# A change to a kernel

A Trainium2 kernel in raw Bass. Each change is traced through the code before it is run; then its result is given, and at the end why.

## The inputs

From the reference program:

~~~python
D_MODEL = 1024
BATCH = 1
SEQ = 256
DEPTH = 1
NORM_EPS = 1e-6
L2_EPS = 1e-6
ROPE_THETA = 500000.0
NEG_INF = -1e30
GDN_HEADS = 8
GDN_DK = 128
GDN_DV = 128
GDN_CONV = 4
GDN_CHUNK = 64
NSA_HEADS = 8
NSA_GROUPS = 2
NSA_REP = NSA_HEADS // NSA_GROUPS
NSA_DK = 128
NSA_DV = 128
ROT_DIM = NSA_DK // 4
CMP_LEN = 32
CMP_STRIDE = 16
SEL_LEN = 64
SEL_TOPK = 16
WINDOW = 512
Q_BLOCK = 128
SEL_FORCE = 1e4
MEM_LEN = 256
XATTN_HEADS = 4
XATTN_DH = 128
N_EXPERTS = 32
TOP_K = 4
D_EXPERT = D_MODEL
SWIGLU_LIMIT = 7.0
SWIGLU_ALPHA = 1.702
MOE_BLOCK = 256
IN_WIDTHS = (
    GDN_HEADS * GDN_DK,
    GDN_HEADS * GDN_DK,
    GDN_HEADS * GDN_DV,
    GDN_HEADS * GDN_DV,
    GDN_HEADS,
    GDN_HEADS,
    NSA_HEADS * NSA_DK,
    NSA_GROUPS * NSA_DK,
    NSA_GROUPS * NSA_DV,
    NSA_GROUPS * NSA_DK,
    NSA_GROUPS * NSA_DV,
    NSA_GROUPS * NSA_DK,
    NSA_GROUPS * NSA_DV,
    NSA_HEADS * 3,
    D_MODEL,
    D_MODEL,
)
D_IN = sum(IN_WIDTHS)
~~~

The reference program's inputs, by name, type and shape:

~~~text
x: float32 [1, 256, 1024]
mem: float32 [1, 256, 1024]
attn_norm_g: float32 [1, 1024]
w_in: float32 [1, 1024, 8744]
gdn_conv_w: float32 [1, 4, 3072]
gdn_a_log: float32 [1, 8]
gdn_dt_bias: float32 [1, 8]
gdn_norm_g: float32 [1, 128]
cmp_pe_k: float32 [1, 32, 128]
cmp_w1_k: float32 [1, 4096, 128]
cmp_w2_k: float32 [1, 128, 128]
cmp_pe_v: float32 [1, 32, 128]
cmp_w1_v: float32 [1, 4096, 128]
cmp_w2_v: float32 [1, 128, 128]
w_branch_a: float32 [1, 1024, 1024]
w_branch_b: float32 [1, 1024, 1024]
w_mix_out: float32 [1, 1024, 1024]
xattn_norm_g: float32 [1, 1024]
mem_norm_g: float32 [1, 1024]
xattn_w_q: float32 [1, 1024, 512]
xattn_w_kv: float32 [1, 1024, 1024]
xattn_w_o: float32 [1, 512, 1024]
ffn_norm_g: float32 [1, 1024]
router_w: float32 [1, 1024, 32]
router_b: float32 [1, 32]
w_gate_up: float32 [1, 32, 1024, 2048]
b_gate_up: float32 [1, 32, 2048]
w_down: float32 [1, 32, 1024, 1024]
b_down: float32 [1, 32, 1024]
final_norm_g: float32 [1024]
~~~

## The kernel

This version passes the check below. Parts that the changes do not touch are left out, as marked.

~~~python
import math
import numpy as np
import concourse.bass as bass
from concourse import mybir
from contextlib import ExitStack
P = 128
D = 1024
KT = D // P
SEQ = 256
TT = SEQ // P
HEADS = 8
GROUPS = 2
REP = HEADS // GROUPS
DH = 128
CONV = 4
ROT = 32
CMP_LEN, CMP_STRIDE = 32, 16
NCMP = (SEQ - CMP_LEN) // CMP_STRIDE + 1
XH = 4
NE = 32
TOPK = 4
CAP = 64
# ... lines 23 to 29 stand in the diff
C_NQ = C_B + 2 * HEADS
C_KC = C_NQ + D
KV = GROUPS * DH
C_VC, C_KS, C_VS, C_KW, C_VW = (C_KC + KV * i for i in range(1, 6))
C_NG = C_KC + 6 * KV
C_MA = C_NG + 3 * HEADS
C_MB = C_MA + D
# ... lines 37 to 44 left out
SLOT = 256
RING = 4
def constants():
# ... lines 48 to 55 left out
    lv = np.zeros((P, LEVELS * P), np.float32)
# ... lines 57 to 76 left out
    return c, lv, r
def build(nc, a, dbg=None):
    f32, bf16, i32 = mybir.dt.float32, mybir.dt.bfloat16, mybir.dt.int32
    ALU, ACT, AX = mybir.AluOpType, mybir.ActivationFunctionType, mybir.AxisListType
    def cols(w, c0, k=KT, n=SLOT):
        return w[:, c0:c0 + n].rearrange("(k p) n -> p k n", p=P)
    w_in = a["w_in"]
    chunks = [cols(w_in, c) for c in range(0, 4 * D, SLOT)]
# ... lines 85 to 101 stand in the diff
    chunks += [cols(a["w_branch_b"], c) for c in range(0, D, SLOT)]
    N_MIX = len(chunks)
    chunks += [cols(a["w_mix_out"], c) for c in range(0, D, SLOT)]
    N_XQ = len(chunks)
    chunks += [cols(a["xattn_w_q"], c) for c in range(0, XH * DH, SLOT)]
# ... lines 107 to 112 stand in the diff
            return ctx.enter_context(nc.sbuf_tensor(name, shape, dt))
        def sem(name):
            return ctx.enter_context(nc.semaphore(name))
        EXPERT = KT * 2 * D + KT * D
        early = sb("early", [P, EXPERT])
        at = {"early": 0, "mid": 0}
        def part(region, name, *dims, rows=P):
# ... lines 120 to 131 left out
        hT = sb("hT", [P, KT, SEQ])
# ... lines 133 to 135 left out
        big = sb("big", [P, 32, SEQ])
        mb = sb("mb", [P, KT, SEQ])
        xkT = sb("xkT", [P, XH, SEQ])
        xv = sb("xv", [P, TT, XH * DH])
        colsA = sb("colsA", [P, P])
        colsB = sb("colsB", [P, 2 * CMP_LEN + 1])
        bspl = sb("bspl", [3 * NE, 3 * D], bf16)[:, :]
# ... lines 143 to 152 left out
        STAGE = 2 * P + 2 * TT * D
        MT_END = STAGE + KT * SEQ
# ... lines 155 to 157 left out
        mT = E(KT, SEQ)
# ... lines 159 to 180 left out
        oaT = E(HEADS, SEQ)
        at["early"] = 0
        obT = E(HEADS, SEQ)
# ... lines 184 to 187 left out
        blk = E(2, CMP_LEN, GROUPS * NCMP)
        S = [E(REP, SEQ) for _ in range(2)]
        PT = [E(TT, REP, SEQ) for _ in range(2)]
        PcT = E(HEADS, SEQ, rows=NCMP)
        w2 = E(2, DH)
        ccT = E(GROUPS * NCMP)
        vc = E(GROUPS, DH, rows=NCMP)
        s1, s1g = E(2, GROUPS * NCMP), E(2, GROUPS * NCMP)
# ... lines 196 to 199 left out
        yaT, mixT = big[:, 8:16, :], big[:, 16:24, :]
# ... lines 201 to 204 left out
        S2 = [big[:, 8 + 4 * i:12 + 4 * i, :] for i in range(2)]
        PTx = tiles(16, TT, XH, SEQ)
        xqT, xoT = big[:, 24:28, :], big[:, 28:32, :]
        names = """c_in rope_in rows_in x_in mem_in wba_in ab_in w2_in rt_in gbrow_in bias_in fg_in out_out
        cols_tr cols_ok sq_n rinv_n xn_n tr_n hT_n
        ba_mm ba_sig sp_lin sp_exp gc_ok gc_exp tp_ok tp_tr tk_ok pads
        proj_done proj_taken conv_ok sig_ok mul_ok
        lv_in sq_ok ss_mm rinv_g qk_ok bc_mm dd_ok ed_ok tab_ok pre_mm qkm_ok kd_ok vt_mm vb_ok u0_ok qd_ok t0_mm t0_ok lt_ok m1_mm m1_ok c_mm tu_ok
# ... lines 213 to 219 stand in the diff
        s = {n: sem(n) for n in names}
        ring_in = [sem(f"ring_in{i}") for i in range(RING)]
        gu_in = [sem(f"gu_in{k}") for k in range(KT)]
        dn_in = [sem(f"dn_in{k}") for k in range(KT)]
        psum = ctx.enter_context(nc.psum_tensor("psum", [P, 8 * 512], f32))
        PB = [psum[:, 512 * i:512 * (i + 1)] for i in range(8)]
        def flat2(v):
            return v.rearrange("p a b -> p (a b)")
# ... lines 228 to 233 left out
        def rw(slot):
            return ring[:, slot, :].rearrange("p (k n) -> p k n", k=KT)
# ... lines 236 to 244 left out
        hTt = M(4, P)
        ys = M(512)
        bselb = M(CAP)
# ... lines 248 to 256 stand in the diff
        mbf = mb[:, :, :].rearrange("p a b -> p (a b)")
        at["rt"] = 0
        def RT(*dims):
            return part(mbf, "rt", *dims)
        PASSES = SEQ // CAP
        NT = PASSES * NE + 2
        lg, lw, msk, oh, eqm, cand, gate = (RT(TT, NE) for _ in range(7))
# ... lines 264 to 269 left out
        wd = early[:, KT * 2 * D:EXPERT].rearrange("p (k n) -> p k n", k=KT)
# ... lines 271 to 281 left out
        def _(sp):
            sp.dma_start(X[:, :, :], a["x"].rearrange("o (t p) d -> p (o t) d", p=P)).then_inc(s["x_in"], 16)
            sp.dma_start(C[:, :], a["tab"]).then_inc(s["c_in"], 16)
            sp.dma_start(memx, a["mem"].rearrange("o (t p) d -> p (o t) d", p=P)).then_inc(s["mem_in"], 16)
            for n, src in enumerate(chunks):
                if n >= RING:
                    sp.wait_ge(s["proj_done"], n - RING + 1)
                k = src.shape[1]
                dst = ring[:, n % RING, 0:k * src.shape[2]].rearrange("p (k n) -> p k n", k=k)
                sp.dma_start(dst, src).then_inc(ring_in[n % RING], 16)
                if n == RING:
                    sp.dma_start(levels, a["levels"]).then_inc(s["lv_in"], 16)
                    sp.dma_start(R[:, :], a["rope"]).then_inc(s["rope_in"], 16)
                if n == N_VS:
                    sp.wait_ge(s["oa_ok"], 4)
                    sp.dma_start(w2[:, 0, :], a["cmp_w2_k"]).then_inc(s["w2_in"], 16)
                    sp.dma_start(w2[:, 1, :], a["cmp_w2_v"]).then_inc(s["w2_in"], 16)
# ... lines 299 to 315 stand in the diff
                    sp.dma_start(wg[:, k, :], a["w_gate_up"][bass.ds(e, 1), k * P:(k + 1) * P, :].rearrange("o p n -> (o p) n")).then_inc(gu_in[k], 16)
                for k in range(KT):
                    sp.wait_ge(s["dn_used"], n * KT + (k + 1 - KT))
                    sp.dma_start(wd[:, k, :], a["w_down"][bass.ds(e, 1), k * P:(k + 1) * P, :].rearrange("o p n -> (o p) n")).then_inc(dn_in[k], 16)
            with sp.Fori(1, NE) as e:
                expert(e, e)
            sp.wait_ge(s["pass_ok"], 1)
            many = sp.value_load(npass[0:1, 0:1], min_val=0, max_val=SEQ)
# ... lines 324 to 327 left out
            sp.wait_ge(s["fin_ok"], 1)
            sp.dma_start(a["out"].rearrange("o (t p) d -> p (o t) d", p=P), X[:, :, :]).then_inc(s["out_out"], 16)
            if dbg:
                for name, ap in dbg(scope):
                    sp.dma_start(a["dbg_" + name], ap).then_inc(s["out_out"], 16)
                sp.wait_ge(s["out_out"], 16 * (1 + len(dbg(scope))))
            else:
                sp.wait_ge(s["out_out"], 16)
        @block.tensor
        def _(pe):
            def mm(out, lhsT, rhs, start=True, stop=True):
                return pe.matmul(out, lhsT, rhs, start=start, stop=stop)
# ... lines 340 to 342 left out
            def norm_T(n):
                src = x3n if n == 3 else Xn if n < 2 else x2n
# ... lines 345 to 364 left out
            def chunk(slot, nth, turn, src, tok=False, tiles=2, half=None, kt=KT):
                bank = PB[slot % 2]
                if half in (None, 0):
                    pe.wait_ge(ring_in[slot], nth)
                    pe.wait_ge(s["proj_taken"], turn)
# ... lines 370 to 378 left out
                if half in (None, 1):
                    last.then_inc(s["proj_done"], 1)
            def chunk_n(n, src, **kw):
                chunk(n % RING, 16 * (n // RING + 1), n + 1, src, **kw)
            with pe.Fori(0, 3) as it:
                for j in range(RING):
                    chunk(j, 16 * it + 16, 4 * it + (j + 1), hT)
            norm_T(1)
            pe.wait_ge(s["tp_ok"], 1)
            pe.wait_ge(s["hT_n"], 8)
            for q in range(4):
                for t in range(TT):
# ... lines 391 to 406 stand in the diff
                if i >= 2:
                    pe.wait_ge(s["rinv_g"], i - 1)
                mm(PB[4 + i % 2], ones, flat2(sq[i % 2])).then_inc(s["ss_mm"], 1)
# ... lines 410 to 416 stand in the diff
                        pe.wait_ge(s["qk_ok"], HEADS)
                        pe.wait_ge(s["rinv_g"], HEADS)
                    elif b >= 2:
                        pe.wait_ge(s["oa_ok"], b - 1)
                    for h in range(2):
                        for t in range(TT):
                            m, k, q = slice((2 * h + t) * P, (2 * h + t + 1) * P), HEADS + 2 * b + h, 2 * b + h
                            f = slice(t * P, (t + 1) * P)
# ... lines 425 to 434 left out
            def after(b, part):
                B = b % 2
                if part == 0:
                    pe.wait_ge(s["tu_ok"], 6 * b + 6)
# ... lines 439 to 466 left out
                else:
                    pe.wait_ge(s["sqo_ok"], b + 1)
                    mm(PB[7], ones, flat2(sqo)).then_inc(s["so_mm"], 1)
            def side(b, gap):
                if b and gap < 5:
                    after(b - 1, gap)
# ... lines 473 to 488 stand in the diff
                    if lv > 1:
                        pe.wait_ge(s["tu_ok"], 6 * b + lv - 1)
                    for m in range(4):
# ... lines 492 to 498 stand in the diff
                            mm(PB[3][:, m * P:(m + 1) * P], Um[B][:, m, :], M1s[:, m, :])
                    for m in range(4):
# ... lines 501 to 547 stand in the diff
                    pe.wait_ge(s["ct_ok"], r - 1)
                for i in range(2):
# ... lines 550 to 555 stand in the diff
                st = steps[i]
                w = st["n"] * P
                if i >= 2:
                    pe.wait_ge(s["sc_read"], i - 1)
                for h in range(REP):
                    o = 2 * (i % 2) * 512 + h * w
                    last = mm(psum[:, 1024 + o:1024 + o + w], st["q"](h), st["k"](h)[:, 0:w])
                last.then_inc(s["sc_mm"], 1)
            def turned(i):
                st = steps[i]
# ... lines 566 to 571 stand in the diff
                last.then_inc(s["tp_mm"], 1)
            scores(0)
            for g in range(GROUPS):
                for j in range(4):
# ... lines 576 to 600 stand in the diff
            pe.wait_ge(s["hT_n"], 12)
            for n in range(N_XQ, N_XO):
                chunk_n(n, hT)
            pe.wait_ge(s["proj_taken"], N_XO + 2)
# ... lines 605 to 615 left out
            pe.wait_ge(s["pv_ok"], 6)
# ... lines 617 to 650 left out
            def down(t, e):
# ... lines 652 to 658 left out
                for k in range(KT):
                    pe.wait_ge(dn_in[k], 32 * t + 16 * (e + 1))
# ... lines 661 to 688 left out
            pe.wait_ge(s["prep_ok"], 1)
# ... lines 690 to 697 left out
        def _(act):
            def fn(out, in_, f=ACT.Copy, **kw):
                return act.activation(out, in_, f, **kw)
            def norm(n, src, junk):
                for t in range(TT):
                    fn(junk[:, t, :], src[:, t, :], ACT.Square, accum_out=stat[:, n, 0, t:t + 1])
                act.drain()
# ... lines 705 to 707 left out
                act.drain()
                fn(stat[:, n, 2, :], stat[:, n, 1, :], ACT.Exp, scale=-0.5).then_inc(s["rinv_n"], 1)
            act.sem_inc(s["proj_taken"], 2)
# ... lines 711 to 715 left out
            fn(gates[:, :, :], PB[7][:, 0:TT * 3 * HEADS].rearrange("p (t n) -> p t n", t=TT), ACT.Sigmoid).then_inc(s["ba_sig"], 1)
# ... lines 717 to 720 left out
            act.drain()
# ... lines 722 to 729 left out
            with act.Fori(0, 3) as it:
                for j in range(RING):
                    act.wait_ge(s["proj_done"], 4 * it + (j + 1))
                    act.wait_ge(s["conv_ok"], 4 * it + (j + 1))
                    fn(raw[:, j % 2, :, CONV - 1:], PB[j % 2].rearrange("p (a b) -> p a b", b=SEQ)).then_inc(s["proj_taken"], 1)
                    act.wait_ge(s["conv_ok"], 4 * it + (j + 3))
                    fn(csg[:, j % 2, :], cy[:, j % 2, :], ACT.Sigmoid).then_inc(s["sig_ok"], 1)
            act.preload_act_table_set("natural_log_exp_and_others")
# ... lines 738 to 750 stand in the diff
                    act.wait_ge(s["qk_ok"], i - 1)
                fn(flat2(lnr[i % 2]), PB[4 + i % 2], ACT.Ln, bias=eps)
                act.drain()
                fn(lnr[i % 2], lnr[i % 2], ACT.Exp, scale=-0.5).then_inc(s["rinv_g"], 1)
# ... lines 755 to 762 stand in the diff
                    fn(flat2(u), PB[5]).then_inc(s["u_ok"], 1)
                elif part == 1:
                    act.wait_ge(s["s_mm"], b + 1)
                    fn(flat2(S1), PB[7][:, 0:SEQ]).then_inc(s["s_ok"], 1)
                elif part == 3:
                    act.wait_ge(s["o_mm"], b + 1)
                    fn(flat2(sqo), PB[5], ACT.Square).then_inc(s["sqo_ok"], 1)
                elif part == 4:
                    act.wait_ge(s["so_mm"], b + 1)
# ... lines 772 to 822 stand in the diff
                w = st["n"] * P
                for h in range(REP):
# ... lines 825 to 833 left out
            for g in range(GROUPS):
                for j in range(4):
# ... lines 836 to 850 stand in the diff
                act.wait_ge(s["proj_done"], n + 1)
                i = 2 * (n - N_XQ)
                fn(xqT[:, i:i + 2, :].rearrange("p a b -> p (a b)"), PB[n % 2]).then_inc(s["proj_taken"], 1)
# ... lines 854 to 857 left out
            for h in range(0, XH, 2):
                act.wait_ge(s["pv_mm"], 5 + h // 2)
                fn(xoT[:, h:h + 2, :].rearrange("p a b -> p (a b)"), PB[h // 2]).then_inc(s["pv_ok"], 1)
            act.wait_ge(s["proj_taken"], N_END + 2)
# ... lines 862 to 864 left out
            def experts(t):
                act.wait_ge(s["pgt_mm"], t + 1)
                fn(PGT.rearrange("p a b c -> p (a b c)"), PB[2]).then_inc(s["pgt_ok"], 1)
                for e in range(2):
                    act.wait_ge(s["act_g"], 2 * t + (e + 1))
                    fn(sg, gg, ACT.Sigmoid, scale=ALPHA).then_inc(s["act_s"], 1)
# ... lines 871 to 885 left out
        def _(dve):
            dr = dve.drain
            def tt(out, a0, a1, op):
                return dve.tensor_tensor(out, a0, a1, op)
# ... lines 890 to 902 left out
            def norm_out(n, dst):
                for b in range(4):
                    dve.wait_ge(s["tr_n"], 4 * n + b + 1)
                    gcol = {0: gain(0), 1: gain(2), 2: gain(1), 3: gain(3)}[n]
                    tt(dst[:, 2 * b:2 * b + 2, :], PB[2 + b].rearrange("p (a b) -> p a b", b=SEQ), bc(gcol[:, 2 * b:2 * b + 2], SEQ), ALU.mult).then_inc(s["hT_n"], 1)
# ... lines 908 to 934 left out
            with dve.Fori(0, 3) as it:
                for j in range(RING):
                    dve.wait_ge(s["proj_taken"], 4 * it + (j + 3))
# ... lines 938 to 953 left out
            for i in range(HEADS):
# ... lines 955 to 962 left out
                if i < 4:
                    stt(f, f, SCALE, flat2(lnr[i % 2]), ALU.mult, ALU.mult).then_inc(s["qk_ok"], 1)
                else:
                    tt(f, f, flat2(lnr[i % 2]), ALU.mult).then_inc(s["qk_ok"], 1)
# ... lines 967 to 969 left out
                tt(flat2(EDB[:, i, :, :]), flat2(EDm[:, i, :, :]), PB[2 + i % 2][:, SEQ:2 * SEQ], ALU.mult).then_inc(s["tab_ok"], 1)
            def before(b, part):
                B = b % 2
                e = slice(2 * b, 2 * b + 2)
                if part == 0:
                    dve.wait_ge(s["pre_mm"], b + 1)
                    tt(flat2(AT[B]), EDB[:, e, :, :].rearrange("p a b c -> p (a b c)"), PB[5], ALU.mult)
                    tt(flat2(QKm[B]), EDm[:, e, :, :].rearrange("p a b c -> p (a b c)"), PB[6], ALU.mult).then_inc(s["qkm_ok"], 1)
# ... lines 978 to 991 left out
                elif part == 3:
                    dr()
                    tt(Um[B], mid(ident, 4), dd, ALU.subtract).then_inc(s["u0_ok"], 1)
                elif part == 4:
                    tt(qd[B], cT[:, e, P:SEQ], eG[:, e, :], ALU.mult).then_inc(s["qd_ok"], 1)
            def after(b, part):
                if part == 0:
                    dve.wait_ge(s["u_mm"], b + 1)
                    dve.tensor_copy(flat2(wT), PB[6][:, 0:SEQ]).then_inc(s["w_ok"], 1)
                elif part == 2:
                    dve.wait_ge(s["ws_mm"], b + 1)
                    tt(vn, u[:, 1:4:2, :], PB[6][:, 0:SEQ].rearrange("p (a b) -> p a b", b=P), ALU.subtract).then_inc(s["vn_ok"], 1)
                elif part == 4:
                    dve.wait_ge(s["lno_ok"], b + 1)
                    tt(flat2(oaT[:, 2 * b:2 * b + 2, :]), flat2(lno), PB[5], ALU.mult).then_inc(s["oa_ok"], 1)
# ... lines 1007 to 1009 left out
            for b in range(HEADS // 2):
                B = b % 2
                for lv in range(1, LEVELS):
                    for half in range(2):
                        gap = 2 * lv - 2 + half
                        if half:
                            dve.wait_ge(s["c_mm"], 6 * b + lv)
                            if lv < LEVELS - 1:
                                tt(flat2(Tm), flat2(Tm), PB[3], ALU.subtract)
                            tt(flat2(Um[B]), flat2(Um[B]), PB[4], ALU.subtract).then_inc(s["tu_ok"], 1)
                        if b and gap < 5:
                            after(b - 1, gap)
                        if b < 3 and gap >= 7:
# ... lines 1023 to 1029 stand in the diff
                    for half in range(2):
                        l = slice(half * CMP_STRIDE, (half + 1) * CMP_STRIDE)
                        pe_cols = colsB[:, CMP_LEN * v + half * CMP_STRIDE:CMP_LEN * v + (half + 1) * CMP_STRIDE]
                        last = tt(blk[:, v, l, g * NCMP:(g + 1) * NCMP], win[:, :, half:half + NCMP], bc(pe_cols, NCMP), ALU.add)
                last.then_inc(s["blk_ok"], 1)
            dve.wait_ge(s["zsig"], 1)
            tt(zs, zs, big[:, 0:8, :], ALU.mult)
            dr()
# ... lines 1038 to 1044 stand in the diff
            for r in range(6):
                i = 8 + 2 * r if r < 4 else 20 + 2 * (r - 4)
                src = big[0:ROT, i:i + 2, :]
                dst = qr[0:ROT, 2 * r:2 * r + 2, :] if r < 4 else src
                dve.wait_ge(s["rope_mm"], r + 1)
                tt(rt1, src, mid(cos, 2), ALU.mult)
                tt(rt2, PB[2 + r % 2][0:ROT, :].rearrange("p (a b) -> p a b", b=SEQ), mid(sin, 2), ALU.mult)
                dr()
                tt(dst, rt1, rt2, ALU.add).then_inc(s["rope_ok"], 1)
# ... lines 1054 to 1063 left out
            tt(sc2, sc2, bc(r1, NCMP), ALU.subtract).then_inc(s["cs_max"], 1)
# ... lines 1065 to 1077 left out
            tt(sc2, sc2, bc(r2, NCMP), ALU.mult).then_inc(s["cs_ok"], 1)
            def maxima(i):
# ... lines 1080 to 1085 left out
                src = psum[:, o:o + REP * w].rearrange("p (a b) -> p a b", b=w)
                dst = st["S"][:, :, 0:w]
                if i < 8:
                    m = C[:, K_CAUSAL - (n - 1) * P:K_CAUSAL + P]
                    stt(dst, src, SCALE, mid(m, REP), ALU.mult, ALU.add).then_inc(s["sc_read"], 1)
                else:
                    ts(dst, src, SCALE, ALU.mult).then_inc(s["sc_read"], 1)
# ... lines 1093 to 1096 left out
            def weights(i):
                st = steps[i]
                dst = st["S"][:, :, 0:st["n"] * P]
# ... lines 1100 to 1102 left out
                dr()
                if st["gate"] is not None:
                    tt(r, r, st["gate"][:, :, 0], ALU.mult)
                    dr()
                tt(dst, dst, bc(r, st["n"] * P), ALU.mult).then_inc(s["pn_ok"], 1)
            maxima(0)
            for i in range(8):
# ... lines 1110 to 1120 stand in the diff
                    v = X[:, :, (n - n0) * SLOT:(n - n0 + 1) * SLOT]
                    tt(v, v, PB[n % 2].rearrange("p (a b) -> p a b", b=SLOT), ALU.add).then_inc(s["proj_taken"], 1)
            residual(N_MIX, N_XQ)
            scale_rows(2, X, x2n)
            norm_out(2, hT)
# ... lines 1126 to 1154 left out
            tt(lw, lg, bc(m1, NE), ALU.subtract).then_inc(s["lg_sub"], 1)
            dr().then_inc(s["lg_ok"], 1)
# ... lines 1157 to 1232 left out
            dr().then_inc(s["fin_acc"], 1)
# ... lines 1234 to 1239 left out
        def _(pool):
            def tt(out, a0, a1, op=ALU.mult):
                return pool.tensor_tensor(out, a0, a1, op)
# ... lines 1243 to 1249 left out
            pool.dma_start(w_ba, cols(w_in, C_B, n=2 * HEADS)).then_inc(s["wba_in"], 16)
            pool.dma_start(w_ng, cols(w_in, C_NG, n=3 * HEADS)).then_inc(s["wba_in"], 16)
# ... lines 1252 to 1259 left out
            pool.drain()
            for i in range(HEADS):
# ... lines 1262 to 1264 left out
                tt(flat2(sq[i % 2]), f, f).then_inc(s["sq_ok"], 1)
            pool.wait_ge(s["lv_in"], 16)
            for b in range(HEADS // 2):
                pool.wait_ge(s["u0_ok"], b + 1)
                for lv in range(1, LEVELS):
                    if lv > 1 or b:
                        pool.wait_ge(s["m1_mm"], 6 * b + lv - 1)
# ... lines 1272 to 1291 stand in the diff
          "b_gate_up", "w_down", "b_down"]
_ROWS = ("attn_norm_g", "xattn_norm_g", "mem_norm_g", "ffn_norm_g", "gdn_a_log", "gdn_dt_bias", "gdn_norm_g", "router_b")
def kernel(**inputs):
# ... lines 1295 to 1307 left out
~~~

## The check

Each version is built for the chip and then run in the instruction-level simulator with its race detector on. The run must end, and the outputs must be finite and agree with the reference within bounds. A version can fail by a data race, a semaphore race, a deadlock, NaN or inf, wrong values, a read of memory that it has not written, or a refusal by the build. The simulator fills memory that was never written with NaN and refuses most reads of bytes that still belong to an earlier tile. The race detector takes semaphore waits and drains, with what follows from them, as order. Queue order serves between TensorE's matmuls and transposes, except in the row-tile case below; on another engine it does not order a compute instruction's write after an earlier compute instruction's read, whatever the distance. It also counts as data races, when nothing orders them, two engines on one PSUM bank and 32-partition quadrant, reads included; two matmuls from different row tiles of one tiling mode into one bank and quadrant; and two Pool instructions in which different Q7 cores both read or both write the same 16 partitions, the cores being counted from each operand's start partition. A wait on an engine's compute instruction covers its earlier compute instructions. Most reads of SBUF or PSUM bytes last written under another tensor's name are refused, padding included.

## Change 1, to the kernel above

~~~diff
--- before.py
+++ after.py
@@ -23,7 +23,6 @@
 EPS = 1e-6
 NEG = -1e30
 LIMIT, ALPHA = 7.0, 1.702
-FILL = (3, 5)
 LEVELS = 7
 SCALE = DH ** -0.5
 C_B = 4 * D
@@ -85,17 +84,16 @@
     chunks += [cols(w_in, C_NQ + c) for c in range(0, D, SLOT)]
     chunks += [cols(w_in, c) for c in (C_KC, C_VC, C_KS, C_KW)]
     chunks += [cols(w_in, C_MA + c) for c in range(0, D, SLOT)]
-    N_LOOP = len(chunks)
-    N_MB = len(chunks)
-    chunks += [cols(w_in, C_MB + c) for c in range(0, D, SLOT)]
+    N_XKV = len(chunks)
+    chunks += [cols(a["xattn_w_kv"], c) for c in range(0, 2 * XH * DH, SLOT)]
     N_VS = len(chunks)
     chunks += [cols(w_in, c) for c in (C_VS, C_VW)]
-    N_XKV = len(chunks)
-    chunks += [cols(a["xattn_w_kv"], c) for c in range(0, 2 * XH * DH, SLOT)]
     N_W1 = len(chunks)
     for w in (a["cmp_w1_k"], a["cmp_w1_v"]):
         v = w.rearrange("(l d) f -> d l f", d=DH)
         chunks += [v[:, l:l + CMP_LEN // 2, :] for l in (0, CMP_LEN // 2)]
+    N_MB = len(chunks)
+    chunks += [cols(w_in, C_MB + c) for c in range(0, D, SLOT)]
     N_BA = len(chunks)
     chunks += [cols(a["w_branch_a"], c) for c in range(0, D, SLOT)]
     N_BB = len(chunks)
@@ -107,6 +105,21 @@
     N_XO = len(chunks)
     chunks += [cols(a["xattn_w_o"], c) for c in range(0, D, SLOT)]
     N_END = len(chunks)
+    N_Z = 4 * D // SLOT - 4
+    fillers = [*range(N_Z, N_VS), *range(N_MB, N_BB)]
+    PRODUCTS = 2 * KT
+    table_goal = [8 * (i + 1) for i in range(HEADS)]
+    first_goal = [table_goal[-1] + 6, table_goal[-1] + 12]
+    start_goal = [first_goal[1] + 50 * b + 2 for b in range(HEADS // 2)]
+    gap_goal = [[start_goal[b] + 8 * (g // 2) + (3, 8)[g % 2] for g in range(2 * LEVELS - 2)] for b in range(HEADS // 2)]
+    tail_goal = [gap_goal[-1][-1] + 6 * (i + 1) for i in range(5)]
+    delta_goal = PRODUCTS * (N_VS - N_Z)
+    w1_goal, w2_goal = delta_goal + 4, delta_goal + 8
+    rope_goal = [w2_goal + 2 * (i + 1) for i in range(6)]
+    cs_goal = rope_goal[-1] + 20
+    ct_goal = [cs_goal + 2 * (i + 1) for i in range(4)]
+    step_goal = [[ct_goal[-1] + 9 * i + 5, ct_goal[-1] + 9 * i + 9] for i in range(8)]
+    all_goal = PRODUCTS * len(fillers)
     ctx = ExitStack()
     with ctx:
         def sb(name, shape, dt=f32):
@@ -213,7 +226,7 @@
         u_mm u_ok w_ok s_mm s_ok ws_mm vn_ok o_mm sqo_ok so_mm lno_ok oa_ok
         blk_ok w1_act w2_mm w2_ok qcopy rope_mm rope_ok
         sc_mm sc_read mx_ok ex_ok pn_ok tp_mm tp_taken cs_mm cs_max cs_exp cs_ok ct_mm ct_ok pv_mm pv_ok
-        zsig z_ok mixed
+        zsig z_ok mb_ok mixed
         lg_mm lg_sub lg_exp lg_ok rk_mm pass_ok prep_ok
         pg_ok gat_mm xg_ok pgt_mm pgt_ok gu_taken act_g act_s h_ok ht_mm ht_ok y_ok scat acc_ok gu_used dn_used
         bsel_ok fin_acc fin_r fin_ok""".split()
@@ -248,9 +261,8 @@
         assert at["mid"] <= 32 * SEQ
         rflat = ring[:, :, :].rearrange("p a b -> p (a b)")
         B3 = 3 * NE
-        DN0 = KT * 2 * D
-        btmp = early[0:B3, DN0:DN0 + 3 * D]
-        bmid = early[0:B3, DN0 + 3 * D:DN0 + 3 * D + 3 * D // 2].bitcast(bf16)
+        bt0 = MT_END + 2 * TT * KV
+        btmp, bmid = early[0:B3, bt0:bt0 + D], early[0:B3, bt0 + D:bt0 + D + D // 2].bitcast(bf16)
         fgb = rflat[:, 0:D]
         bselv = bselb.bitcast(bf16)
         rb = small[0:1, 0:NE]
@@ -299,17 +311,14 @@
                     sp.dma_start(w_rt[:, :, :], a["router_w"].rearrange("(k p) n -> p k n", p=P)).then_inc(s["rt_in"], 16)
                     sp.dma_start(rb, a["router_b"]).then_inc(s["rt_in"], 16)
             sp.wait_ge(s["pv_ok"], 4)
-            sp.wait_ge(s["mixed"], 1)
-            for i in range(3):
-                sp.dma_start(btmp[i * NE:(i + 1) * NE, 0:2 * D], a["b_gate_up"]).then_inc(s["bias_in"], 16)
-                sp.dma_start(btmp[i * NE:(i + 1) * NE, 2 * D:3 * D], a["b_down"]).then_inc(s["bias_in"], 16)
+            sp.wait_ge(s["prep_ok"], 1)
+            sp.wait_ge(s["mixed"], 4)
             for k in range(KT):
                 sp.dma_start(wg[:, k, :], a["w_gate_up"][0, k * P:(k + 1) * P, :]).then_inc(gu_in[k], 16)
+            for k in range(KT):
+                sp.dma_start(wd[:, k, :], a["w_down"][0, k * P:(k + 1) * P, :]).then_inc(dn_in[k], 16)
             sp.wait_ge(s["proj_done"], N_END)
             sp.dma_start(fgb, a["final_norm_g"].rearrange("(o d) -> o d", o=1).to_broadcast([P, D])).then_inc(s["fg_in"], 16)
-            sp.wait_ge(s["prep_ok"], 1)
-            for k in range(KT):
-                sp.dma_start(wd[:, k, :], a["w_down"][0, k * P:(k + 1) * P, :]).then_inc(dn_in[k], 16)
             def expert(n, e):
                 for k in range(KT):
                     sp.wait_ge(s["gu_used"], n * KT + (k + 1 - KT))
@@ -391,16 +400,24 @@
                     last = tr(PB[6][:, (q * TT + t) * HEADS:(q * TT + t + 1) * HEADS], TP[:, q, t * P:(t + 1) * P])
             last.then_inc(s["tp_tr"], 1)
             filled = [0]
-            def fill(count):
-                for j in range(filled[0], min(filled[0] + count, 2 * KT * (N_LOOP - 12))):
-                    n, i, k = 12 + j // (2 * KT), j // KT % 2, j % KT
+            def fill(goal):
+                goal = min(goal, all_goal)
+                for j in range(filled[0], goal):
+                    n, i, k = fillers[j // PRODUCTS], j // KT % 2, j % KT
                     if (i, k) == (0, 0):
                         pe.wait_ge(ring_in[n % RING], 16 * (n // RING + 1))
                         pe.wait_ge(s["proj_taken"], n + 1)
-                    last = mm(PB[n % 2][:, i * SEQ:(i + 1) * SEQ], rw(n % RING)[:, k, i * P:(i + 1) * P], hT[:, k, :], k == 0, k == KT - 1)
+                        if n == N_BA:
+                            pe.wait_ge(s["z_ok"], 1)
+                    out = PB[n % 2][:, i * SEQ:(i + 1) * SEQ]
+                    src = mT if N_XKV <= n < N_VS else oaT if n >= N_BA else hT
+                    if N_XKV + 2 <= n < N_VS:
+                        last = mm(out, src[:, k, i * P:(i + 1) * P], rw(n % RING)[:, k, :], k == 0, k == KT - 1)
+                    else:
+                        last = mm(out, rw(n % RING)[:, k, i * P:(i + 1) * P], src[:, k, :], k == 0, k == KT - 1)
                     if (i, k) == (1, KT - 1):
                         last.then_inc(s["proj_done"], 1)
-                filled[0] += count
+                filled[0] = max(filled[0], goal)
             pe.wait_ge(s["gbrow_in"], 16 * HEADS)
             for i in range(HEADS):
                 pe.wait_ge(s["sq_ok"], i + 1)
@@ -410,7 +427,7 @@
                 if i >= 2:
                     pe.wait_ge(s["tab_ok"], i - 1)
                 mm(PB[2 + i % 2], C[0:1, K_ONES:K_ONES + P], GBrow[0:1, i, :]).then_inc(s["bc_mm"], 1)
-                fill(8)
+                fill(table_goal[i])
             def before(b, part):
                 if part == 0:
                     if b == 0:
@@ -473,16 +490,16 @@
                 if b < 3 and gap in (6, 8):
                     before(b + 1, (gap - 6) // 2)
             before(0, 0)
-            fill(6)
+            fill(first_goal[0])
             before(0, 1)
-            fill(6)
+            fill(first_goal[1])
             for b in range(HEADS // 2):
                 B = b % 2
                 pe.wait_ge(s["u0_ok"], b + 1)
                 for m in range(4):
                     last = tr(PB[2][:, m * P:(m + 1) * P], Um[B][:, m, :])
                 last.then_inc(s["t0_mm"], 1)
-                fill(2)
+                fill(start_goal[b])
                 pe.wait_ge(s["t0_ok"], b + 1)
                 for lv in range(1, LEVELS):
                     pe.wait_ge(s["lt_ok"], 6 * b + lv)
@@ -492,7 +509,7 @@
                         last = mm(PB[2][:, m * P:(m + 1) * P], LT[:, m, :], Tm[:, m, :])
                     last.then_inc(s["m1_mm"], 1)
                     side(b, 2 * lv - 2)
-                    fill(FILL[0])
+                    fill(gap_goal[b][2 * lv - 2])
                     pe.wait_ge(s["m1_ok"], 6 * b + lv)
                     if lv < LEVELS - 1:
                         for m in range(4):
@@ -501,47 +518,47 @@
                         last = mm(PB[4][:, m * P:(m + 1) * P], M1s[:, m, :], Um[B][:, m, :])
                     last.then_inc(s["c_mm"], 1)
                     side(b, 2 * lv - 1)
-                    fill(FILL[1])
+                    fill(gap_goal[b][2 * lv - 1])
             for part in range(5):
                 after(3, part)
-                fill(3)
-            fill(16 * N_LOOP)
-            for n in range(N_MB, N_VS):
-                chunk_n(n, hT)
-            for n in range(N_VS, N_XKV):
+                fill(tail_goal[part])
+            fill(delta_goal)
+            for n in range(N_VS, N_W1):
                 chunk_n(n, hT, tok=True)
-            for n in range(N_XKV, N_W1):
-                chunk_n(n, mT, tok=n >= N_XKV + 2)
+            pe.wait_ge(s["oa_ok"], 4)
+            pe.wait_ge(s["tu_ok"], 6 * 4)
             for v in range(2):
+                pe.wait_ge(s["blk_ok"], v + 1)
                 for l in range(CMP_LEN):
                     n = N_W1 + 2 * v + l // 16
                     if l % 16 == 0:
                         pe.wait_ge(ring_in[n % RING], 16 * (n // RING + 1))
-                        if l == 0:
-                            pe.wait_ge(s["proj_taken"], n + 1)
-                            pe.wait_ge(s["blk_ok"], v + 1)
                     w = ring[:, n % RING, (l % 16) * P:(l % 16 + 1) * P]
-                    last = mm(PB[v][:, 0:GROUPS * NCMP], w, blk[:, v, l, :], l == 0, l == CMP_LEN - 1)
+                    last = mm(PB[4 + v][:, 0:GROUPS * NCMP], w, blk[:, v, l, :], l == 0, l == CMP_LEN - 1)
                     if l % 16 == 15:
                         last.then_inc(s["proj_done"], 1)
+            fill(w1_goal)
             pe.wait_ge(s["w1_act"], 2)
             pe.wait_ge(s["w2_in"], 32)
-            mm(PB[0][:, 0:GROUPS * NCMP], w2[:, 0, :], s1[:, 0, :])
+            mm(PB[4][:, 0:GROUPS * NCMP], w2[:, 0, :], s1[:, 0, :])
             for g in range(GROUPS):
-                last = mm(PB[0][0:NCMP, 64 + g * DH:64 + (g + 1) * DH], s1[:, 1, g * NCMP:(g + 1) * NCMP], w2[:, 1, :])
+                last = mm(PB[4][0:NCMP, 64 + g * DH:64 + (g + 1) * DH], s1[:, 1, g * NCMP:(g + 1) * NCMP], w2[:, 1, :])
             last.then_inc(s["w2_mm"], 1)
+            fill(w2_goal)
             pe.wait_ge(s["rope_in"], 16)
             for r in range(6):
                 if r >= 2:
                     pe.wait_ge(s["rope_ok"], r - 1)
                 src = big[0:ROT, 8 + 2 * r:10 + 2 * r, :] if r < 4 else big[0:ROT, 20 + 2 * (r - 4):22 + 2 * (r - 4), :]
                 mm(PB[2 + r % 2][0:ROT, :], R[:, R_ROT:R_ROT + ROT], src.rearrange("p a b -> p (a b)")).then_inc(s["rope_mm"], 1)
+                fill(rope_goal[r])
             pe.wait_ge(s["w2_ok"], 1)
             for t in range(TT):
                 for h in range(HEADS):
                     g = h // REP
                     last = mm(PB[4][:, (t * HEADS + h) * 16:(t * HEADS + h) * 16 + NCMP], big[:, 8 + h, t * P:(t + 1) * P], ccT[:, g * NCMP:(g + 1) * NCMP])
             last.then_inc(s["cs_mm"], 1)
+            fill(cs_goal)
             pe.wait_ge(s["cs_ok"], 1)
             for r in range(4):
                 if r >= 2:
@@ -550,6 +567,7 @@
                     for t in range(TT):
                         last = tr(PB[6 + r % 2][0:NCMP, i * SEQ + t * P:i * SEQ + (t + 1) * P], sc[:, t, 2 * r + i, :])
                 last.then_inc(s["ct_mm"], 1)
+                fill(ct_goal[r])
             pe.wait_ge(s["ct_ok"], 4)
             pe.wait_ge(s["rope_ok"], 6)
             def scores(i):
@@ -566,6 +584,8 @@
                 pe.wait_ge(s["pn_ok"], i + 1)
                 if i:
                     pe.wait_ge(s["tp_taken"], i)
+                if i == 4:
+                    pe.wait_ge(s["pv_ok"], 2)
                 for kt in range(st["n"]):
                     for h in range(REP):
                         last = tr(PB[6 + kt][:, h * P:(h + 1) * P], st["S"][:, h, kt * P:(kt + 1) * P])
@@ -576,25 +596,23 @@
                     i = 4 * g + j
                     if i < 7:
                         scores(i + 1)
+                    fill(step_goal[i][0])
                     turned(i)
+                    fill(step_goal[i][1])
                 pe.wait_ge(s["tp_taken"], 4 * g + 4)
-                if g:
-                    pe.wait_ge(s["pv_ok"], 2)
                 for h in range(REP):
-                    o = PB[h // 2][:, (h % 2) * SEQ:(h % 2 + 1) * SEQ]
+                    o = PB[6 + h // 2][:, (h % 2) * SEQ:(h % 2 + 1) * SEQ]
                     mm(o, vc[:, g, :], PcT[:, g * REP + h, :], True, False)
                     for br in range(2):
                         mm(o, vtok[:, br, 0, g * DH:(g + 1) * DH], PT[br][:, 0, h, :], False, False)
                         last = mm(o[:, P:SEQ], vtok[:, br, 1, g * DH:(g + 1) * DH], PT[br][:, 1, h, P:SEQ], False, br == 1)
                     if h % 2:
                         last.then_inc(s["pv_mm"], 1)
+            fill(all_goal)
             pe.wait_ge(s["pv_ok"], 4)
-            pe.wait_ge(s["z_ok"], 1)
-            for n in range(N_BA, N_BB):
-                chunk_n(n, oaT)
             for n in range(N_BB, N_MIX):
                 chunk_n(n, obT)
-            pe.wait_ge(s["mixed"], 1)
+            pe.wait_ge(s["mixed"], 4)
             for n in range(N_MIX, N_XQ):
                 chunk_n(n, mixT, tok=True)
             norm_T(2)
@@ -738,13 +756,28 @@
             act.wait_ge(s["mem_in"], 16)
             act.wait_ge(s["tr_n"], 4)
             norm(1, memx, Xn)
-            taken = iter(range(12, N_LOOP))
-            def out(count=1):
-                for _ in range(count):
-                    n = next(taken, None)
-                    if n is not None:
-                        act.wait_ge(s["proj_done"], n + 1)
-                        fn(flat2(big[:, 2 * (n - 12):2 * (n - 12) + 2, :]), PB[n % 2]).then_inc(s["proj_taken"], 1)
+            drained = [0]
+            def out(goal):
+                while PRODUCTS * (drained[0] + 1) <= min(goal, all_goal):
+                    n = fillers[drained[0]]
+                    act.wait_ge(s["proj_done"], n + 1)
+                    if n < N_XKV:
+                        i = 2 * (n - N_Z)
+                        fn(flat2(big[:, i:i + 2, :]), PB[n % 2]).then_inc(s["proj_taken"], 1)
+                    elif n < N_XKV + 2:
+                        act.wait_ge(s["qd_ok"], 4)
+                        i = 2 * (n - N_XKV)
+                        fn(flat2(xkT[:, i:i + 2, :]), PB[n % 2]).then_inc(s["proj_taken"], 1)
+                    elif n < N_VS:
+                        i = SLOT * (n - N_XKV - 2)
+                        fn(xv[:, :, i:i + SLOT], PB[n % 2].rearrange("p (a b) -> p a b", b=SLOT)).then_inc(s["proj_taken"], 1)
+                    elif n < N_BA:
+                        i = 2 * (n - N_MB)
+                        fn(flat2(mb[:, i:i + 2, :]), PB[n % 2]).then_inc(s["proj_taken"], 1)
+                    else:
+                        i = 2 * (n - N_BA)
+                        fn(flat2(yaT[:, i:i + 2, :]), PB[n % 2]).then_inc(s["proj_taken"], 1)
+                    drained[0] += 1
             for i in range(HEADS):
                 act.wait_ge(s["ss_mm"], i + 1)
                 if i >= 2:
@@ -755,8 +788,7 @@
                 act.wait_ge(s["dd_ok"], i + 1)
                 fn(EDm[:, i, :, :], ddh[i % 2], ACT.Exp)
                 fn(eG[:, i, :], PB[2 + i % 2][:, P:SEQ], ACT.Exp).then_inc(s["ed_ok"], 1)
-                if i % 2:
-                    out()
+                out(table_goal[i])
             def after(b, part):
                 if part == 0:
                     act.wait_ge(s["u_mm"], b + 1)
@@ -772,51 +804,45 @@
                     fn(flat2(lno), PB[7], ACT.Ln, scale=1.0 / DH, bias=eps)
                     act.drain()
                     fn(lno, lno, ACT.Exp, scale=-0.5).then_inc(s["lno_ok"], 1)
+            out(first_goal[1])
             for b in range(HEADS // 2):
                 act.wait_ge(s["t0_mm"], b + 1)
                 fn(flat2(Tm), PB[2]).then_inc(s["t0_ok"], 1)
+                out(start_goal[b])
                 for lv in range(1, LEVELS):
                     act.wait_ge(s["m1_mm"], 6 * b + lv)
                     fn(flat2(M1s), PB[2]).then_inc(s["m1_ok"], 1)
                     if b and 2 * lv - 2 < 5:
                         after(b - 1, 2 * lv - 2)
-                    if lv % 2 == 0:
-                        out()
+                    out(gap_goal[b][2 * lv - 2])
                     if b and 2 * lv - 1 < 5:
                         after(b - 1, 2 * lv - 1)
+                    out(gap_goal[b][2 * lv - 1])
             for part in range(5):
                 after(3, part)
-            out(N_LOOP)
+                out(tail_goal[part])
+            out(delta_goal)
             act.preload_act_table(ACT.Sigmoid)
-            for n in range(N_MB, N_VS):
-                act.wait_ge(s["proj_done"], n + 1)
-                i = 2 * (n - N_MB)
-                fn(mb[:, i:i + 2, :].rearrange("p a b -> p (a b)"), PB[n % 2], ACT.Sigmoid).then_inc(s["proj_taken"], 1)
-            fn(big[:, 24:32, :], big[:, 24:32, :], ACT.Sigmoid)
             act.wait_ge(s["oa_ok"], 4)
             fn(zs, big[:, 0:8, :], ACT.Sigmoid).then_inc(s["zsig"], 1)
-            for n in range(N_VS, N_XKV):
+            for n in range(N_VS, N_W1):
                 act.wait_ge(s["proj_done"], n + 1)
                 fn(vtok[:, n - N_VS, :, :].rearrange("p a b -> p (a b)"), PB[n % 2]).then_inc(s["proj_taken"], 1)
-            for n in range(N_XKV, N_W1):
-                act.wait_ge(s["proj_done"], n + 1)
-                i = n - N_XKV
-                if i < 2:
-                    fn(xkT[:, 2 * i:2 * i + 2, :].rearrange("p a b -> p (a b)"), PB[n % 2]).then_inc(s["proj_taken"], 1)
-                else:
-                    fn(xv[:, :, (i - 2) * SLOT:(i - 1) * SLOT], PB[n % 2].rearrange("p (a b) -> p a b", b=SLOT)).then_inc(s["proj_taken"], 1)
+            fn(big[:, 24:32, :], big[:, 24:32, :], ACT.Sigmoid)
             for v in range(2):
                 act.wait_ge(s["proj_done"], N_W1 + 2 * v + 2)
-                fn(s1g[:, v, :], PB[v][:, 0:GROUPS * NCMP], ACT.Sigmoid).then_inc(s["proj_taken"], 2)
+                fn(s1g[:, v, :], PB[4 + v][:, 0:GROUPS * NCMP], ACT.Sigmoid).then_inc(s["proj_taken"], 2)
             act.preload_act_table_set("natural_log_exp_and_others")
             act.wait_ge(s["w2_mm"], 1)
-            fn(ccT, PB[0][:, 0:GROUPS * NCMP])
-            fn(vc, PB[0][0:NCMP, 64:64 + KV].rearrange("p (a b) -> p a b", b=DH)).then_inc(s["w2_ok"], 1)
+            fn(ccT, PB[4][:, 0:GROUPS * NCMP])
+            fn(vc, PB[4][0:NCMP, 64:64 + KV].rearrange("p (a b) -> p a b", b=DH)).then_inc(s["w2_ok"], 1)
+            out(cs_goal)
             act.wait_ge(s["cs_max"], 1)
             fn(sc, sc, ACT.Exp).then_inc(s["cs_exp"], 1)
             for r in range(4):
                 act.wait_ge(s["ct_mm"], r + 1)
                 fn(PcT[:, 2 * r:2 * r + 2, :].rearrange("p a b -> p (a b)"), PB[6 + r % 2][0:NCMP, :]).then_inc(s["ct_ok"], 1)
+                out(ct_goal[r])
             def exps(i):
                 st = steps[i]
                 act.wait_ge(s["mx_ok"], i + 1)
@@ -836,15 +862,16 @@
                     i = 4 * g + j
                     if i < 7:
                         exps(i + 1)
+                    out(step_goal[i][0])
                     turned(i)
+                    out(step_goal[i][1])
                 for h in range(0, REP, 2):
                     act.wait_ge(s["pv_mm"], 2 * g + h // 2 + 1)
-                    fn(obT[:, g * REP + h:g * REP + h + 2, :].rearrange("p a b -> p (a b)"), PB[h // 2]).then_inc(s["pv_ok"], 1)
-            for n in range(N_BA, N_MIX):
-                act.wait_ge(s["proj_done"], n + 1)
-                i = 2 * ((n - N_BA) % 4)
-                dst = yaT if n < N_BB else mixT
-                fn(dst[:, i:i + 2, :].rearrange("p a b -> p (a b)"), PB[n % 2]).then_inc(s["proj_taken"], 1)
+                    fn(obT[:, g * REP + h:g * REP + h + 2, :].rearrange("p a b -> p (a b)"), PB[6 + h // 2]).then_inc(s["pv_ok"], 1)
+            out(all_goal)
+            act.preload_act_table(ACT.Sigmoid)
+            fn(mb[:, :, :], mb[:, :, :], ACT.Sigmoid).then_inc(s["mb_ok"], 1)
+            act.preload_act_table_set("natural_log_exp_and_others")
             act.wait_ge(s["proj_taken"], N_XQ + 2)
             norm(2, X, x2n)
             for n in range(N_XQ, N_XO):
@@ -1023,7 +1050,7 @@
                             before(b + 1, gap - 7)
             for part in range(5):
                 after(3, part)
-            dve.wait_ge(s["proj_taken"], N_LOOP + 2)
+            dve.wait_ge(s["proj_taken"], N_XKV + 2)
             for v in range(2):
                 for g in range(GROUPS):
                     win = big[:, 16 + 2 * v + g, :].rearrange("p (m b) -> p b m", b=CMP_STRIDE)
@@ -1038,7 +1065,7 @@
             stt(flat2(oaT), flat2(oaT), colsB[:, 2 * CMP_LEN:2 * CMP_LEN + 1], flat2(zs), ALU.mult, ALU.mult).then_inc(s["z_ok"], 1)
             for v in range(2):
                 dve.wait_ge(s["proj_taken"], N_W1 + 2 * v + 4)
-                tt(s1[:, v, :], s1g[:, v, :], PB[v][:, 0:GROUPS * NCMP], ALU.mult).then_inc(s["w1_act"], 1)
+                tt(s1[:, v, :], s1g[:, v, :], PB[4 + v][:, 0:GROUPS * NCMP], ALU.mult).then_inc(s["w1_act"], 1)
             dve.wait_ge(s["qcopy"], 1)
             dve.wait_ge(s["rope_in"], 16)
             cos, sin = R[:, R_COS:R_COS + SEQ], R[:, R_SIN:R_SIN + SEQ]
@@ -1110,11 +1137,15 @@
                 if i < 7:
                     maxima(i + 1)
                 weights(i)
-            dve.wait_ge(s["proj_taken"], N_MIX + 2)
+            dve.wait_ge(s["mb_ok"], 1)
             tt(yaT, yaT, big[:, 24:32, :], ALU.mult)
-            tt(mixT, mixT, mb[:, :, :], ALU.mult)
-            dr()
-            tt(mixT, mixT, yaT, ALU.add).then_inc(s["mixed"], 1)
+            dve.wait_ge(s["proj_taken"], N_BB + 2)
+            for n in range(N_BB, N_MIX):
+                f = slice(2 * (n - N_BB), 2 * (n - N_BB) + 2)
+                dve.wait_ge(s["proj_done"], n + 1)
+                tt(flat2(mixT[:, f, :]), flat2(mb[:, f, :]), PB[n % 2], ALU.mult).then_inc(s["proj_taken"], 1)
+                dr()
+                tt(mixT[:, f, :], mixT[:, f, :], yaT[:, f, :], ALU.add).then_inc(s["mixed"], 1)
             def residual(n0, n1):
                 for n in range(n0, n1):
                     dve.wait_ge(s["proj_done"], n + 1)
@@ -1272,20 +1303,28 @@
                     m = levels[:, lv * P:(lv + 1) * P]
                     tt(LT, AT[b % 2], m.unsqueeze(1).to_broadcast([P, 4, P])).then_inc(s["lt_ok"], 1)
             pool.wait_ge(s["oa_ok"], 4)
-            pool.wait_ge(s["proj_taken"], N_LOOP + 2)
+            pool.wait_ge(s["proj_taken"], N_XKV + 2)
             pool.tensor_copy(qr, big[:, 8:16, :]).then_inc(s["qcopy"], 1)
-            pool.wait_ge(s["bias_in"], 16 * 6)
-            pool.tensor_copy(bspl, btmp)
-            pool.drain()
-            tt(btmp, btmp, bspl, ALU.subtract)
-            pool.drain()
-            pool.tensor_copy(bmid, btmp)
-            pool.drain()
-            tt(btmp, btmp, bmid, ALU.subtract)
-            pool.drain()
-            pool.tensor_copy(bspl[NE:2 * NE, :], bmid[NE:2 * NE, :])
-            pool.drain()
-            pool.tensor_copy(bspl[2 * NE:3 * NE, :], btmp[2 * NE:3 * NE, :]).then_inc(s["prep_ok"], 1)
+            pool.wait_ge(s["w1_act"], 2)
+            for c in range(3):
+                src = a["b_gate_up"][:, c * D:(c + 1) * D] if c < 2 else a["b_down"]
+                bs = bspl[:, c * D:(c + 1) * D]
+                for i in range(3):
+                    pool.dma_start(btmp[i * NE:(i + 1) * NE, :], src).then_inc(s["bias_in"], 16)
+                pool.wait_ge(s["bias_in"], 48 * (c + 1))
+                pool.tensor_copy(bs, btmp)
+                pool.drain()
+                tt(btmp, btmp, bs, ALU.subtract)
+                pool.drain()
+                pool.tensor_copy(bmid, btmp)
+                pool.drain()
+                tt(btmp, btmp, bmid, ALU.subtract)
+                pool.drain()
+                pool.tensor_copy(bs[NE:2 * NE, :], bmid[NE:2 * NE, :])
+                pool.drain()
+                pool.tensor_copy(bs[2 * NE:3 * NE, :], btmp[2 * NE:3 * NE, :])
+                pool.drain()
+            pool.drain().then_inc(s["prep_ok"], 1)
 _DEPTH = ["attn_norm_g", "w_in", "gdn_conv_w", "gdn_a_log", "gdn_dt_bias", "gdn_norm_g", "cmp_pe_k", "cmp_w1_k",
           "cmp_w2_k", "cmp_pe_v", "cmp_w1_v", "cmp_w2_v", "w_branch_a", "w_branch_b", "w_mix_out", "xattn_norm_g",
           "mem_norm_g", "xattn_w_q", "xattn_w_kv", "xattn_w_o", "ffn_norm_g", "router_w", "router_b", "w_gate_up",
~~~

### Trace

1. Hunks, in order.
 - `FILL` goes. Chunk order becomes 0..27 `w_in`, 28..31 `xattn_w_kv`, 32..33 VS/VW, 34..37 W1, 38..41 MB, 42..45 BA, 46..49 BB, 50..53 MIX, 54..55 XQ, 56..59 XO.
 - Goal tables are added. `mb_ok` is added.
 - `btmp`/`bmid` move from column 16384 of `early` to `bt0` = 6400+1024 = 7424, ending at 8960.
 - SP loses the bias loads and waits for `prep_ok` and `mixed` 4 before `wg` and `wd`.
 - PE: `fill(goal)` covers chunks 12..31 and 38..45. W1 and W2 move to PB[4]/PB[5], PV to PB[6]/PB[7].
 - ACT: `out(goal)` drains by chunk kind, and the sigmoid of `mb` is late.
 - DVE: BB is drained straight into `mixT`; `mixed` counts 4.
 - Pool: the bias split runs in three pieces with its own DMAs.

2. Goals: 28 fillers, `all_goal` 448. Table goals are 8..64, first 70/76, start 78/128/178/228, last gap 276, tails 282..306, `delta_goal` 320, W1 324, W2 328, rope 330..340, cs 360, ct 362..368, steps 373..440. The PE chunk order is 12..31, 32, 33, 34..37, 38..45, 46 onward. It is monotone, so `proj_done` n+1 names chunk n.

3. Can `fill` and `out` lock each other? Filler m starts at product 16m and needs `proj_taken` for filler m-2, which completed at 16(m-1).
 - First: chunk 12 needs 13 = 2+11, from the conv loop.
 - Middle: chunk 28 ends at 272. ACT takes it at `out(276)`, behind `m1_ok` of level 6. PE wants it only at product 288, in `fill(294)`. Chunk 29 ends at 288 and is taken at `out(288)` after `after(3, 1)`; PE wants it at 304.
 - Each ACT `out(g)` stands after the ACT work that PE needs to reach `fill(g)`: `m1_ok` precedes the even gap, and `after(b - 1, 1)` precedes `out` of gap 1. No cycle here.

4. Around W1: ACT gives 2+34 = 36 after chunk 33, then 38 and 40. DVE waits for `N_W1 + 2 * v + 4` = 38 and 40, both exact. Chunk 38 waits for 39, met by 40; chunk 39 waits for 40. Chunk 40 starts at 352 inside `fill(cs_goal)` and needs 41. ACT reaches `out(cs_goal)` after `w2_mm`, which PE issued earlier, and `cs_mm` precedes that fill. The waits resolve.

5. Steps: chunk 42 starts at 384 in `fill(386)` and needs chunk 40, drained at 368. Chunk 43 at 400 needs 41, drained at `out(386)`. Chunk 44 at 416 needs 42, drained at `out(400)` in step 3. Chunk 45 at 432 needs 43, drained at `out(418)`. ACT's `exps(i + 1)` depends on `scores(i + 1)`, issued before PE's fill. Clear.

6. SP: at n = 32 it issues the chunk, then waits for `oa_ok` 4. Does PE need chunk 33 before that? Filling to 320 uses up to 31, all issued, and `after(3, 4)` uses no ring slot. The ring otherwise follows `proj_done` n-3.

7. PSUM. W1 writes PB[4] and PB[5] without a `proj_taken` wait. PB[4]'s last reader is the `Um` subtraction, PB[5]'s is the `oaT` product; `pe.wait_ge(s["oa_ok"], 4)` and `tu_ok` 24 close both. W2 reuses PB[4] after `w1_act` 2, `cs_mm` after `w2_ok`. PV enters PB[6]/PB[7] after `tp_taken` 4g+4. `turned(4)` returns to them after `pv_ok` 2, which ACT gives before its g=1 loop. Scores use banks 2 to 5, so fillers own banks 0 and 1. The second half's start flag clears bits only after the first half's group is complete.

8. `yaT` is `big[:, 8:16, :]`, the unroped queries, and is now written from step 3 on. Readers: Pool's `qcopy`, DVE rope, PE rope and `cs_mm`. DVE waits for `qcopy`; `cs_max` follows `cs_mm`; ACT has waited for `cs_max` and `mx_ok`. Every printed reader is behind. `mixT` covers KS/KW; DVE writes it only after `proj_done` 47, behind all scores.

9. `xkT` waits for `qd_ok` 4, which comes in block 2's gap 11 on DVE, so no hang. What else shares `xkT`, `xv` or `hT` is in left-out lines; `hT` is now read until product 384. The printed `sb` lines give all three their own tensors, and no printed line overwrites them meanwhile. `mT` is written before PE's `hT_n` 8 wait.

10. `mb`: ACT copies chunks 38..41, then the sigmoid reads in place with no drain. Is that unordered on one engine? The write of 41 raises `proj_taken` to 44; PE waits for 44 at chunk 43; ACT waits for its `proj_done`. That chain orders it. The same kind of chain covers `big[:, 24:32, :]`: chunk 27's 30, PE chunk 29, `proj_done` 30.

11. DVE mix: `mb_ok` covers ACT's earlier `yaT` writes. `proj_taken` reaches 48 before DVE's own increments, so ACT and DVE increments do not mix. PE's chunk 48 wait of 49 is DVE's first. `dr()` separates the product from the add and also the `yaT` product from its reader. After BB the count is 52, after MIX 56 = `N_XQ + 2`. One PSUM operand per instruction is legal.

12. Bias staging: 7424..8960 must be dead. `blk` has 1920 columns; `vtok` 1024 after `MT_END` would put `blk` at exactly 7424, though the placing lines are left out. Pool waits for `w1_act` 2, which lies behind every W1 matmul. Within a piece, all three DMAs are waited for at 48, 96 and 144, full totals as the Trainium skill's page "DMA: Bandwidth & Descriptors" demands. Drains separate each Pool step, including those whose start partition shifts to 32 or 64, and the last copy from the next DMA. Float32 to float32 needs no cast. Rows 0..31 keep the high part, 32..63 the middle, 64..95 the low. `qcopy` comes before the new wait, so DVE rope is not held.

13. `wg` and `wd` overwrite `early`. `prep_ok` closes staging, and `mixed` 4 lies behind the last `obT` matmul, so `oaT`, `vtok` and `PT` are also finished. The removed `mixed` 1 waits have been replaced by 4 on both PE and SP.

14. Shapes: `xv` chunks use `mT` as the stationary operand and 256 weight columns, giving [P, 2, 256]; `xkT` gets two heads per chunk. The results agree with the old formula.

15. Forecast: no fault follows from the printed lines. The riskiest new access is the bias DMA into columns 7424 onward, closed by `pool.wait_ge(s["w1_act"], 2)` if `blk` lies there; aliases in unseen layout lines are the remaining doubt. The version should pass.

Verdict before the run: it passes the check (chance of passing: 77 in 100).

### Result

The version passed the check.

## Why change 1 passed

A near version failed with a data race:

~~~text
RaceCondition: Single-core race (core 0)
WRITE(early) without proper synchronization with prior op READ(early) which is Pool instruction #92, but this WRITE is only synchronized with Pool instructions through #65. The current op is SDMA packets on HWDGE queue of SP (qSPDynamicHW) engines 0,1,2,3,4,5,6,7,8,9,10,11,12,13,14,15 (#69 on engine 0).
Prior Instruction I-4730 :  PL TensorCopy out=[dt.bfloat16@bspl_set+198656:[[3072, 32], [1, 1024]]] in=[dt.float32@early_set+1580288:[[24576, 32], [1, 1024]]] 
[cut]
~~~

From that version to this one:

~~~diff
--- before.py
+++ after.py
@@ -312,4 +312,5 @@
                     sp.dma_start(rb, a["router_b"]).then_inc(s["rt_in"], 16)
             sp.wait_ge(s["pv_ok"], 4)
+            sp.wait_ge(s["prep_ok"], 1)
             sp.wait_ge(s["mixed"], 4)
             for k in range(KT):
~~~

The riskiest place is the bias staging in `early`. `bt0` is 6400 + 1024 = 7424, so `btmp` and `bmid` fill columns 7424 to 8959. The `wg` loads cover columns 0 to 16383. SP must therefore not load the first expert before Pool has finished its third piece.

`sp.wait_ge(s["prep_ok"], 1)` ensures this, because the increment sits on a Pool drain after the last copy. `pv_ok` comes from ACT and `mixed` from DVE, and no printed wait behind either covers the Pool pieces.

The near version lacks only that line, and its message fits. The Pool read offset is 1580288 = 64 × 24576 + 7424, and the output offset is 198656 = 64 × 3072 + 2048. That is `pool.tensor_copy(bs[2 * NE:3 * NE, :], btmp[2 * NE:3 * NE, :])` at c = 2. The SP write was ordered only behind Pool #65, and the read is #92. The message does not print the writing line. It is likely the `wg` load for k = 3, whose columns 6144 to 8191 include 7424.

The rule comes from the message and the check: a DMA write issued by one engine needs a semaphore path from another engine's earlier read. At the start of staging, `pool.wait_ge(s["w1_act"], 2)` orders the bias DMAs behind the W1 matmuls that read `blk`.

On a chip. No chip run of this version is shown, and a pass in the simulator leaves that open.

The trace in hindsight. The forecast was right. Step 13 decided it: "`prep_ok` closes staging" is the wait whose removal raced, although step 15 called the opening DMA the riskiest access. Recounted: 28 fillers, goals up to 440 before `all_goal` 448, `proj_taken` 36, 38, 40, 48, 52 and 56 all agree with the code. Step 12 placed `blk` at 7424 by a guess over left-out lines, and steps 8 and 9 also rested on unseen aliases. The pass settles for the simulator that no such alias raced. The near message confirms column 7424 for `btmp`, not the place of `blk`.

To carry over. When staging moves into a region that later loads overwrite, check that the loading queue waits on a completion from the engine that reads the staging last; waits on other engines' progress count only if they follow from that engine.
